# A change to a kernel

A Trainium2 kernel in raw Bass. Each change is traced through the code before it is run; then its result is given, and at the end why.

## The inputs

From the reference program:

~~~python
D_MODEL = 1024
BATCH = 1
SEQ = 128
DEPTH = 2
DEC_BATCH = 1
DEC_SEQ = 256
PAST_LEN = 128
GRID_W = 64
N_MIXERS = 2
EPS = 1e-6
N_MOD = 9
D_FF = 2816
FFN_RES = 0.5
D_RNN = 1280
RG_BLOCKS = 10
RG_BLOCK = D_RNN // RG_BLOCKS
CONV_W = 4
CONV_PAD_L = (CONV_W - 1) // 2
RG_C = 8.0
GLA_HEADS = 4
GLA_QK = D_MODEL // 2
GLA_V = D_MODEL
GLA_DK = GLA_QK // GLA_HEADS
GLA_DV = GLA_V // GLA_HEADS
GLA_RANK = 16
GLA_TAU = 16.0
GLA_CHUNK = 32
GLA_IN = 2 * GLA_QK + 2 * GLA_V + 2 * GLA_RANK
kernel_name = "hybrid_rglru_gla_diffusion_step"
~~~

The reference program's inputs, by name, type and shape:

~~~text
x_prompt: float32 [1, 128, 1024]
x_sample: float32 [1, 256, 1024]
c: float32 [1, 1024]
state_rglru: float32 [1, 1, 2, 1280]
state_gla: float32 [1, 1, 2, 4, 128, 256]
c_ctx: float32 [1024]
ada_w: float32 [2, 1024, 9216]
ada_b: float32 [2, 9216]
norm_g: float32 [2, 3, 1024]
ffn_w_in: float32 [2, 2, 1024, 5632]
ffn_w_out: float32 [2, 2, 2816, 1024]
rg_w_in: float32 [1, 1024, 2560]
rg_conv_w: float32 [1, 4, 1280]
rg_conv_b: float32 [1, 1280]
rg_w_a: float32 [1, 2, 10, 128, 128]
rg_b_a: float32 [1, 2, 1280]
rg_w_i: float32 [1, 2, 10, 128, 128]
rg_b_i: float32 [1, 2, 1280]
rg_lambda: float32 [1, 2, 1280]
rg_w_out: float32 [1, 1280, 1024]
gla_w_in: float32 [1, 1024, 3104]
gla_w_g2: float32 [1, 2, 16, 512]
gla_b_g: float32 [1, 2, 512]
gla_norm: float32 [1, 1024]
gla_w_out: float32 [1, 1024, 1024]
final_norm: float32 [1024]
~~~

## The kernel

This version passes the check below. Parts that the changes do not touch are left out, as marked.

~~~python
from contextlib import ExitStack
import numpy as np
import concourse.bass as bass
from concourse import mybir
F32 = mybir.dt.float32
F32R = mybir.dt.float32r
U8 = mybir.dt.uint8
ACT = mybir.ActivationFunctionType
ALU = mybir.AluOpType
P = 128
D = 1024
DC = D // P
TP, TS = 128, 256
# ... lines 14 to 19 left out
DF = 2816
FC = DF // P
DR = 1280
RC = DR // P
CW = 4
HEADS = 4
# ... lines 26 to 30 left out
LEVELS = [64, 32, 16, 8, 4, 2, 1]
NLEV = len(LEVELS)
XPAD = 1 + TP + 2 + TS + 2
XW = TP + 2 + TS
XGROUPS = [(0, TP, 0), (TP + 2, TS, 1)]
HALF = RC // 2
RING = 4
# ... lines 38 to 46 left out
for _name, _n, _w in PHASES:
    assert _n % RING == 0
    BASE[_name], COUNT[_name] = len(WIDTH), _n
# ... lines 50 to 57 stand in the diff
for _name, _w in [("c", 2 * DC), ("ada_b", 2 * ADA_PER_LAYER), ("norm_g", 6 * DC), ("final_g", DC),
                  ("conv_w", RC * CW), ("conv_b", RC), ("gate_b", 4 * RC), ("lam", 2 * RC), ("h0", 2 * RC),
                  ("gla_b", 2 * HEADS), ("gla_g", DC), ("wz", DC * 2 * RANK), ("ident", P)]:
# ... lines 61 to 63 left out
def build(nc, d):
    ctx = ExitStack()
    def sb(name, shape, dt=F32, scope=None):
        return (scope or ctx).enter_context(nc.sbuf_tensor(name, shape, dt))
    def sem(name):
        return ctx.enter_context(nc.semaphore(name))
    with ctx:
        x = sb("x", [P, DC, T])
        raw = sb("raw", [P, RING, WMAX])
        w_hi_sb = sb("w_hi_sb", [P, RING, WMAX], F32R)
        w_lo_sb = sb("w_lo_sb", [P, RING, WMAX], F32R)
# ... lines 75 to 81 stand in the diff
        eps = sb("eps", [P, 1])
        rgc = sb("rgc", [P, 12, 2 * RC])
        rg_state = sb("rg_state", [P, 2, RC])
# ... lines 85 to 99 left out
        ada_first = sb("ada_first", [P, ADA_START, DC * P], F32, first_scope)
# ... lines 101 to 121 left out
        ga = sb("ga", [P, HALF, XW], F32, rgb_scope)
        gv = sb("gv", [P, HALF, XW], F32, rgb_scope)
        gix = sb("gix", [P, HALF, XW], F32, rgb_scope)
        rgb_scope.close()
# ... lines 126 to 135 stand in the diff
        bl = extra[:, at:at + 4 * HEADS].rearrange("p (h j) -> p h j", h=HEADS)
        ebl = extra[:, at + 4 * HEADS:at + 6 * HEADS].rearrange("p (h j) -> p h j", h=HEADS)
        at += 6 * HEADS
        zt = extra[:, at:at + NT * 2 * RANK].rearrange("p (a b) -> p a b", a=NT)
        at += NT * 2 * RANK
        zT = extra[0:2 * RANK, at:at + T]
        masks = sb("masks", [P, NLEV, P], U8, ctx)
# ... lines 143 to 158 stand in the diff
        conv_b = sm("conv_b")
        lam = sm("lam")
        h0 = sm("h0").rearrange("p (d m) -> p d m", d=2)
# ... lines 162 to 167 left out
        s0 = ada_raw[:, :, :].rearrange("p a b -> p (a b)").rearrange("p (h d v) -> p h d v", h=HEADS, d=2)
        small_loaded = sem("small_loaded")
        masks_loaded = sem("masks_loaded")
        masks_made = sem("masks_made")
        wg2_loaded = sem("wg2_loaded")
        x_loaded = sem("x_loaded")
        s0_loaded = sem("s0_loaded")
# ... lines 175 to 179 left out
        drained = sem("drained")
        ada_loaded = [sem(f"ada_loaded{s}") for s in range(ADA_RING)]
# ... lines 182 to 187 stand in the diff
        pool_seq = sem("pool_seq")
        dve_seq = sem("dve_seq")
# ... lines 190 to 198 left out
        h_ready = sem("h_ready")
# ... lines 200 to 211 left out
        rg_y = sem("rg_y")
# ... lines 213 to 231 left out
        rg_a = sem("rg_a")
        rg_a2 = sem("rg_a2")
# ... lines 234 to 253 left out
        class Seq:
# ... lines 255 to 263 left out
            def step(self, ins):
                self.mark(ins)
                self.wait()
# ... lines 267 to 284 left out
        def _(sp):
            def load_block(src, i, b):
                s = b % RING
                sp.dma_start(raw[:, s, 0:src.shape[2]],
                             src[bass.ds(RING * i + b, 1)].rearrange("a p k -> p (a k)")).then_inc(w_loaded[s], 16)
            def phase(name, src):
                base = BASE[name]
                start = 0 if base else 1
                with sp.Fori(start, COUNT[name] // RING) as i:
                    for b in range(RING):
                        sp.wait_ge(w_split, RING * i + (base + b - RING + 1))
# ... lines 296 to 320 stand in the diff
                sp.wait_ge(h_ready, 8 * 6 + m + 1)
                sp.dma_start(d["y"][:, m, :], y_out[:, m, :]).then_inc(out_done, 16)
            sp.wait_ge(out_done, 16 * DC)
            sp.wait_ge(state_out, 16 * (HEADS + 1))
        @block.gpsimd
        def _(pool):
            seq = Seq(pool, pool_seq)
# ... lines 328 to 332 left out
            def ada_run(first, n):
                with pool.Fori(0, n // ADA_RING) as i:
                    for b in range(ADA_RING):
                        pool.wait_ge(ada_used, ADA_RING * i + (first + b - ADA_RING + 1))
                        pool.wait_ge(consts, 1)
# ... lines 338 to 347 stand in the diff
                        if q:
                            pool.wait_ge(sum_done, q)
                        seq.step(nc.gpsimd.tensor_tensor(ss[:, :], x[:, m, :], x[:, m, :], ALU.mult))
                        continue
                    seq.step(nc.gpsimd.tensor_tensor(sq[:, :], x[:, m, :], x[:, m, :], ALU.mult))
                    add = nc.gpsimd.tensor_tensor(ss[:, :], ss[:, :], sq[:, :], ALU.add)
                    if m == DC - 2:
                        add.then_inc(ss_ready, 1)
                    else:
# ... lines 357 to 377 stand in the diff
                    pool.wait_ge(osum_done, hd)
                nc.gpsimd.tensor_tensor(ss[:, :], qk[:, hd, 0, :], qk[:, hd, 0, :], ALU.mult)
                nc.gpsimd.tensor_tensor(sq[:, :], qk[:, hd, 1, :], qk[:, hd, 1, :], ALU.mult).then_inc(osum, 1)
            for hd in range(HEADS):
# ... lines 382 to 384 left out
                for l, s in enumerate(LEVELS):
# ... lines 386 to 388 left out
                    if n >= 2:
                        pn = n - 2
                        pool.wait_ge(s_done, pn // NLEV * (NLEV + 1) + pn % NLEV + 2)
# ... lines 392 to 405 left out
        def _(pe):
            def tile(out, slot, ks, hi, lo, start, stop, at=0):
                for j, k in enumerate(ks):
# ... lines 409 to 411 left out
                    last = pe.matmul(out, w_lo_sb[:, slot, w], hi[k], start=False,
                                     stop=stop and j == len(ks) - 1)
                return last
# ... lines 415 to 439 stand in the diff
                    pe.wait_ge(consts, 1)
                pe.wait_ge(sq_ready, q + 1)
                for t in range(NT):
                    tok = slice(t * P, (t + 1) * P)
                    pe.matmul(sum_ps[:, t:t + 1], ss[:, tok], ones[:, 0:1], start=True, stop=False)
                    last = pe.matmul(sum_ps[:, t:t + 1], sq_last[:, tok], ones[:, 0:1], start=False, stop=True)
                last.then_inc(sum_done, 1)
                pe.wait_ge(diag_ready, q + 1)
                pe.matmul(rinv, ones[:, :], diag[:, :, :].rearrange("p a b -> p (a b)"), start=True,
                          stop=True).then_inc(rinv_ready, 1)
            def arriving(base, ks, chunks, ready, n0):
# ... lines 451 to 453 left out
                for k in range(early):
                    pe.wait_ge(ready, n0 + k + 1)
                    for b in range(RING):
                        tile(bank[b][:, 0:T], b, [k], *chunks, k == 0, False, k)
# ... lines 458 to 478 stand in the diff
                with pe.Fori(0, n // RING) as i:
                    for b in range(RING):
                        half, t = b % 2, b // 2
                        if half == 0:
                            pe.wait_ge(drained, RING * i + (base + b - 2))
# ... lines 484 to 500 stand in the diff
            pe.wait_ge(drained, base)
            pe.wait_ge(xc_ready, RC)
            for b in range(4):
                pe.wait_ge(w_split, base + b + 1)
                for t in range(RC):
                    g = b * RC + t
                    m = (b // 2) * HALF + t // 2
                    if g >= RING:
# ... lines 509 to 521 stand in the diff
            pe.wait_ge(drained, base)
            arriving(base, range(DC), h_chunks, h_ready, DC * 4)
# ... lines 524 to 531 left out
            for b in range(RING, DC):
                pe.wait_ge(drained, base + b - RING + 1)
                pe.wait_ge(w_split, base + b + 1)
                tile(bank[b % RING][:, 0:T], b % RING, range(DC), *h_chunks, True, True).then_inc(w_used, 1)
# ... lines 536 to 564 left out
            def r_block(b):
# ... lines 566 to 571 left out
                tile(bank[b % 2][:, 0:T], b % RING, range(DC), *h_chunks, True, True).then_inc(w_used, 1)
# ... lines 573 to 665 left out
        def _(act):
            A = nc.scalar.activation
            seq = Seq(act, act_seq)
            def hi_of(n, i=None, per=0):
                s = n % RING
                off = 0 if i is None else i
# ... lines 672 to 679 left out
            def norm_stats(q):
                if q == 0:
                    act.wait_ge(x_loaded, 16)
                    act.wait_ge(consts, 2)
                else:
                    act.wait_ge(x_ready, DC * q)
                A(sq_last[:, :], x[:, DC - 1, :], ACT.Square).then_inc(sq_ready, 1)
                nc.scalar.preload_act_table_set("sqrt_and_others")
                act.wait_ge(sum_done, q + 1)
                A(rstd[:, 0:NT], sum_ps, ACT.Sqrt, bias=eps[:, :], scale=1.0 / D).then_inc(std_ready, 1)
            def norm_apply(q, tables):
                nc.scalar.preload_act_table_set(tables)
                layer, j = layer_of(q)
                for m in range(DC):
                    act.wait_ge(y_ready, DC * q + m + 1)
                    for t0, n, g in GROUPS:
                        shift = mod[:, layer, 3 * j * DC + m, g:g + 1]
                        last = A(col_major(h_hi[:, m, t0:t0 + n], q, n), row_major(tmp_a[:, m % 2, t0:t0 + n], q, n),
                                 ACT.Identity, bias=shift)
                    last.then_inc(hhi_ready, 1)
            def norm(q, tables):
                norm_stats(q)
                norm_apply(q, tables)
            def ffn_in(f):
                base = BASE[f"ffn_in{f}"]
                def turn(i):
                    off = 0 if i is None else i
                    for p in range(2):
                        pp = FC - 2 + p if i is None else p
                        act.wait_ge(w_used, off * RING + (base + 2 * pp + 1))
                        A(tmp_b[:, p, 0:T], bank[2 * p][:, 0:T], ACT.Silu).then_inc(silu_ready, 1)
                        for b in range(2):
                            if i is None:
                                ahead(base + 2 * pp + b)
                            else:
                                hi_of(base + 2 * p + b + RING, i)
                        act.wait_ge(drained, off * RING + (base + 2 * pp + 2))
                        act.wait_ge(consts, 1)
                        out = a_hi[:, pp, :] if i is None else \
                            a_hi[:, bass.ds(i * 2 + p, 1), :].rearrange("p a t -> p (a t)")
                        A(out, tmp_a[:, p, 0:T], ACT.Copy).then_inc(ahi_ready, 1)
                with act.Fori(0, FC // 2 - 1) as i:
                    turn(i)
                turn(None)
# ... lines 724 to 726 left out
            def copy_states(hd):
# ... lines 728 to 730 left out
                A(pst[:, :, :], bank[3][:, :].rearrange("p (a b) -> p a b", a=2), ACT.Copy).then_inc(u_copied, 1)
                act.wait_ge(u_copied, hd + 1)
                act.dma_start(d["gla_state"][hd], pst[:, :, :]).then_inc(state_out, 16)
            def copy_outputs(hd):
                act.wait_ge(o_done, hd + 1)
                for c in range(2):
                    last = A(qk[:, hd, c, :], bank[6 + c][:, 0:T], ACT.Copy)
# ... lines 738 to 756 stand in the diff
            norm(1, "gelu_apprx_tanh_and_others")
            base = BASE["rg_in"]
            for b in range(2 * RC):
# ... lines 760 to 767 left out
                else:
                    act.wait_ge(conv_done, m + 1)
                    A(xc_hi[:, m, :], xc[:, m, :], ACT.Copy).then_inc(xchi_ready, 1)
                ahead(base + b)
            act.wait_ge(drained, BASE["rg_gates"])
            A(gate[:, :, :], gate[:, :, :], ACT.Gelu_apprx_tanh).then_inc(gelu_ready, 1)
            base = BASE["rg_gates"]
            act.wait_ge(rgc_ready, 4)
            for b in range(4):
                half, dr = b // 2, b % 2
                for n in range(HALF):
# ... lines 779 to 783 left out
                    for kind, out in ((0, tmp_a[:, c % 2, :]), (1, gix[:, n, :])):
# ... lines 785 to 789 left out
                        if b and n == 0 and kind == 0:
                            act.wait_ge(rg_y, b)
                        A(out, bank[g % RING][:, 0:XW], ACT.Tanh, bias=rgc[:, kind, col],
                          scale=0.5).then_inc(gate_drained, 1)
                    act.wait_ge(gate_drained, b * RC + 2 * n + 1)
                    A(ga[:, n, :], tmp_a[:, c % 2, :], ACT.Exp, bias=rgc[:, 2, col],
                      scale=rgc[:, 2, col]).then_inc(rg_a, 1)
# ... lines 797 to 799 left out
                act.wait_ge(rg_dve, (b + 1) * HALF)
                A(gv[:, :, :], gv[:, :, :], ACT.Sqrt, scale=0.25).then_inc(rg_sqrt, 1)
                if dr == 1:
                    act.wait_ge(rg_y, b + 1)
                    mm = slice(half * HALF, (half + 1) * HALF)
                    A(xc_hi[:, mm, 0:T], gate[:, mm, :], ACT.Copy).then_inc(rg_yhi, 1)
# ... lines 806 to 812 stand in the diff
            ffn_in(2)
            only_weights("ffn_out2")
# ... lines 815 to 820 left out
            A(zt, bank[4][:, 0:NT * 2 * RANK].rearrange("p (a b) -> p a b", a=NT), ACT.Copy).then_inc(z_copied, 1)
            act.wait_ge(z_done, 2)
            A(zT, bank[5][0:2 * RANK, 0:T], ACT.Copy).then_inc(z_copied, 1)
            for u in range(2 * HEADS):
# ... lines 825 to 831 left out
                A(t, t, ACT.Ln, bias=1.0).then_inc(sp_ready, 1)
                if dr:
                    ahead(BASE["gla_qk"] + RING + hd)
            for s in range(2 * DC):
                for n in (2 * s, 2 * s + 1):
                    hd, l = divmod(n, NLEV + 1)
                    if l:
# ... lines 839 to 841 left out
                        A(e, e, ACT.Exp, scale=1.0 / TAU).then_inc(e_ready, 1)
# ... lines 843 to 873 left out
                if s >= DC:
                    act.wait_ge(w_used, BASE["gla_v"] + s + 1)
                    A(sr[:, s - DC, :], bank[s % 2][:, 0:T], ACT.Copy).then_inc(r_copied, 1)
            copy_states(HEADS - 1)
            act.wait_ge(r_copied, DC)
            A(sr[:, :, :], sr[:, :, :], ACT.Silu).then_inc(osr, 1)
# ... lines 880 to 882 left out
            A(rstd[:, :], osum_ps, ACT.Sqrt, bias=eps[:, :], scale=1.0 / DV).then_inc(ostd, 1)
            for m in range(DC):
                act.wait_ge(og, m + 1)
                A(h_hi[:, m, :], sr[:, m, :], ACT.Copy).then_inc(oghi, 1)
# ... lines 887 to 892 left out
        def _(dve):
            V = nc.vector
            seq = Seq(dve, dve_seq)
            def lo_of(n, i=None):
                s = n % RING
                off = 0 if i is None else i
                w = WIDTH[n]
                dve.wait_ge(w_hi, off * RING + (n + 1))
                V.tensor_tensor(w_lo_sb[:, s, 0:w], raw[:, s, 0:w], w_hi_sb[:, s, 0:w].bitcast(F32),
                                ALU.subtract).then_inc(w_split, 1)
# ... lines 903 to 912 stand in the diff
                seq.step(V.scalar_tensor_tensor(gain[:, q, :, :], mod[:, layer, (3 * j + 1) * DC:(3 * j + 2) * DC, :],
                                                1.0, g, ALU.add, ALU.mult))
            def make_halfgate(f):
                layer, j = f // 2, 2 * (f % 2)
                seq.step(V.tensor_scalar(halfgate[:, f, :, :], mod[:, layer, (3 * j + 2) * DC:(3 * j + 3) * DC, :],
                                         0.5, None, ALU.mult))
            def norm_stats(q):
                dve.wait_ge(std_ready, q + 1)
                seq.step(V.reciprocal(rstd[:, 0:NT], rstd[:, 0:NT]))
                V.tensor_tensor(diag[:, :, :], ident.rearrange("p (a b) -> p a b", a=1).to_broadcast([P, NT, P]),
                                rstd[:, 0:NT].rearrange("p (a b) -> p a b", b=1).to_broadcast([P, NT, P]),
                                ALU.mult).then_inc(diag_ready, 1)
            def norm(q):
                norm_stats(q)
                norm_apply(q)
            def norm_apply(q):
                dve.wait_ge(rinv_ready, q + 1)
                if q == 6:
                    for m in range(DC):
                        V.scalar_tensor_tensor(y_out[:, m, :], x[:, m, :], final_g[:, m:m + 1], rinv,
                                               ALU.mult, ALU.mult).then_inc(h_ready, 1)
                    return
                layer, j = layer_of(q)
                def scaled(m):
                    for t0, n, g in GROUPS:
                        last = V.scalar_tensor_tensor(tmp_a[:, m % 2, t0:t0 + n], x[:, m, t0:t0 + n],
                                                      gain[:, q, m, g:g + 1], rinv[:, t0:t0 + n], ALU.mult, ALU.mult)
                    last.then_inc(y_ready, 1)
                def low(m):
                    dve.wait_ge(hhi_ready, DC * q + m + 1)
                    for t0, n, g in GROUPS:
                        shift = mod[:, layer, 3 * j * DC + m, g:g + 1]
                        last = V.scalar_tensor_tensor(col_major(h_lo[:, m, t0:t0 + n], q, n),
                                                      row_major(tmp_a[:, m % 2, t0:t0 + n], q, n), shift,
                                                      col_major(h_hi[:, m, t0:t0 + n].bitcast(F32), q, n),
                                                      ALU.add, ALU.subtract)
                    last.then_inc(h_ready, 1)
                scaled(0)
                for m in range(DC):
                    if m + 1 < DC:
                        if m:
# ... lines 954 to 961 stand in the diff
                        pp = FC - 2 + p if i is None else p
                        def weights(b):
                            if i is None:
                                ahead(base + 2 * pp + b)
                            else:
                                lo_of(base + 2 * p + b + RING, i)
                        weights(0)
                        dve.wait_ge(silu_ready, off * 2 + (FC * f + pp + 1))
                        dve.wait_ge(w_used, off * RING + (base + 2 * pp + 2))
                        dve.wait_ge(w_split, off * RING + min(base + 2 * pp + RING + 1, BLOCKS))
# ... lines 972 to 981 stand in the diff
            def update_x(m, q, bk, scale_of):
                for t0, n, g in GROUPS:
                    last = V.scalar_tensor_tensor(row_major(x[:, m, t0:t0 + n], q, n),
# ... lines 985 to 991 stand in the diff
                        m = b // 2
                        dve.wait_ge(w_used, base + b + 1)
                        update_x(m, None, m % 2, lambda m, g: halfgate[:, f, m, g:g + 1])
                        n_x[0] += 1
# ... lines 996 to 1001 stand in the diff
                    dve.wait_ge(w_used, base + b + 1)
                    update_x(b, q, b % RING, lambda m, g: mod[:, layer, 5 * DC + m, g:g + 1])
                    n_x[0] += 1
                    dve.wait_ge(x_ready, n_x[0])
                    V.sem_inc(drained, 1)
# ... lines 1007 to 1013 stand in the diff
            V.tensor_scalar(rgc[:, 7, :], rgc[:, 6, :], 1.0, None, ALU.add).then_inc(rgc_ready, 1)
            dve.wait_ge(csil_ready, 2)
            seq.step(V.tensor_tensor(wz_lo[:, :, :], wz, wz_hi[:, :, :].bitcast(F32), ALU.subtract))
# ... lines 1017 to 1023 left out
            seq.step(V.tensor_tensor(rgc[:, 9, :], rgc[:, 9, :], rgc[:, 11, :], ALU.add))
            seq.step(V.tensor_scalar(rgc[:, 2, :], rgc[:, 9, :], -4.0, None, ALU.mult))
            V.tensor_scalar(rgc[:, 3, :], rgc[:, 9, :], -8.0, None, ALU.mult)
# ... lines 1027 to 1041 stand in the diff
            norm(1)
            base = BASE["rg_in"]
            for b in range(2 * RC):
                m = b // 2
                if b % 2 == 0:
# ... lines 1047 to 1050 left out
                    for k in range(1, CW):
                        ins = V.scalar_tensor_tensor(xc[:, m, :], xr[:, k:k + XW], conv_w[:, m, k:k + 1],
# ... lines 1053 to 1057 left out
                    V.sem_inc(drained, 1)
# ... lines 1059 to 1066 left out
            for b in range(4):
                half, dr = b // 2, b % 2
                for n in range(HALF):
# ... lines 1070 to 1072 left out
                    dve.wait_ge(rg_a2, c + 1)
                    V.scalar_tensor_tensor(gix[:, n, :], gix[:, n, :], 1.0, xc[:, m, :], ALU.add, ALU.mult)
                    V.scalar_tensor_tensor(gv[:, n, :], gv[:, n, :], 1.0, tmp_b[:, c % 2, :], ALU.add,
                                           ALU.mult).then_inc(rg_dve, 1)
# ... lines 1077 to 1092 left out
                src = yf[:, :, TP - 1] if dr == 0 else gv[:, :, 0]
                cp = V.tensor_copy(rg_state[:, dr, mm], src)
                if dr == 0:
                    cp.then_inc(rg_y, 1)
# ... lines 1097 to 1105 left out
                                           ALU.mult)
                last.then_inc(rg_y, 1)
                dve.wait_ge(rg_yhi, half + 1)
# ... lines 1109 to 1130 stand in the diff
                dve.wait_ge(w_used, BASE["gla_qk"] + b + 1)
                V.tensor_scalar(qk[:, b // 2, b % 2, :], bank[b % RING][:, 0:T], 1.0 if b % 2 else QSCALE, None,
                                ALU.mult).then_inc(drained, 1)
# ... lines 1134 to 1136 left out
            for hd in range(HEADS):
                take_qk(RING + hd)
                ahead(BASE["gla_qk"] + RING + hd)
                for dr in range(2):
# ... lines 1141 to 1148 left out
                    V.tensor_tensor_scan(bcum[:, hd, dr, back], reset[:, :], lg[:, back], 0.0, ALU.mult,
                                         ALU.add).then_inc(b_ready, 1)
# ... lines 1151 to 1154 left out
            dve.wait_ge(masks_made, 1)
            def merge(n):
# ... lines 1157 to 1160 left out
                if l == 0:
                    if hd == 3:
                        dve.wait_ge(o_done, 1)
                    V.tensor_scalar(buf, ps, 2.0, None, ALU.mult).then_inc(s_drained, 1)
# ... lines 1165 to 1169 left out
            def states_before(hd):
                dve.wait_ge(u_done, hd + 1)
                dve.wait_ge(s0_loaded, 16)
# ... lines 1173 to 1176 left out
            for s in range(2 * DC):
                if s - 1 in STATE_AT:
                    states_before(STATE_AT.index(s - 1))
                for n in (2 * s, 2 * s + 1):
                    hd, l = divmod(n, NLEV + 1)
                    if l:
# ... lines 1183 to 1185 left out
                        V.tensor_tensor(e, e, qk[:, hd, :, :], ALU.mult).then_inc(qkt_ready, 1)
# ... lines 1187 to 1193 left out
                if s in TURN_AT:
# ... lines 1195 to 1199 left out
                    V.tensor_tensor(kbar[:, 2:4, :], kbar[:, 2:4, :], k12, ALU.mult).then_inc(kbar_ready, 1)
                ahead(BASE["gla_v"] + s)
                if s == DC - 1:
# ... lines 1203 to 1207 left out
                    V.sem_inc(drained, DC)
# ... lines 1209 to 1212 left out
            def head_diag(hd):
                V.tensor_tensor(diags[hd % 2], ident.rearrange("p (a b) -> p a b", a=1).to_broadcast([P, NT, P]),
                                rstd[:, hd * NT:(hd + 1) * NT].rearrange("p (a b) -> p a b", b=1
                                                                         ).to_broadcast([P, NT, P]),
                                ALU.mult).then_inc(odiag, 1)
# ... lines 1218 to 1220 left out
            for hd in range(HEADS):
# ... lines 1222 to 1228 left out
                for c in range(2):
                    m = 2 * hd + c
                    V.tensor_tensor(sr[:, m, :], sr[:, m, :], qk[:, hd, c, :], ALU.mult).then_inc(og, 1)
                if hd == HEADS - 1:
                    dve.wait_ge(og, DC)
                    V.sem_inc(drained, DC)
# ... lines 1235 to 1243 left out
def lay_out(i):
    c_ = np.ascontiguousarray
# ... lines 1246 to 1249 left out
    def m_tiles(w, m_first=None):
        k, n = w.shape
# ... lines 1252 to 1258 stand in the diff
            w = i["ffn_w_in"][l, j].reshape(DC, P, 2, FC, P).transpose(3, 2, 1, 0, 4)
            fi.append(w.reshape(2 * FC, P, DC * P))
# ... lines 1261 to 1291 left out
def kernel(**inputs):
# ... lines 1293 to 1306 left out
    c_ = np.ascontiguousarray
    return c_(y[None, :TP]), c_(y[None, TP:]), c_(rg), c_(gla)
~~~

## The check

Each version is built for the chip and then run in the instruction-level simulator with its race detector on. The run must end, and the outputs must be finite and agree with the reference within bounds. A version can fail by a data race, a semaphore race, a deadlock, NaN or inf, wrong values, a read of memory that it has not written, or a refusal by the build. The simulator fills memory that was never written with NaN and refuses most reads of bytes that still belong to an earlier tile.

## Change 1, to the kernel above

~~~diff
--- before.py
+++ after.py
@@ -50,8 +50,11 @@
     WIDTH += [_w] * _n
 BLOCKS = len(WIDTH)
 ADA_PER_LAYER = N_MOD * DC
-ADA_START, ADA_FFN = 2 * DC, 2 * FC
-ADA_GATES = 2 * ADA_PER_LAYER - ADA_START - 2 * ADA_FFN
+ADA_START, ADA_IN, ADA_OUT = 2 * DC, 2 * FC, 2 * DC
+ADA_LAST = 2 * ADA_PER_LAYER - ADA_START - 2 * (ADA_IN + ADA_OUT)
+assert ADA_LAST == DC
+ADA_PE = 6
+ADA_ORDER = [0, 1, 6, 7, 2, 8, 9, 10, 3, 4, 11, 12, 5, 13, 14, 15]
 ADA_RING = 2
 SMALL = {}
 _at = 0
@@ -75,7 +78,9 @@
         ada_raw = sb("ada_raw", [P, ADA_RING, DC * P])
         small = sb("small", [P, SMALL_W])
         csil = sb("csil", [P, DC, 2])
-        mod = sb("mod", [P, 2, ADA_PER_LAYER, 2])
+        mod_all = sb("mod_all", [P, 2 * ADA_PER_LAYER, 2])
+        mod = mod_all[:, :, :].rearrange("p (l j) c -> p l j c", l=2)
+        mod_turn = sb("mod_turn", [P, RING, 2])
         gain = sb("gain", [P, 6, DC, 2])
         halfgate = sb("halfgate", [P, 4, DC, 2])
         ones = sb("ones", [P, P])
@@ -126,10 +131,12 @@
         out_scope = ExitStack()
         y_out = sb("y_out", [P, DC, T], F32, out_scope)
         out_scope.close()
+        mask_in = y_out[:, :, :].rearrange("p m t -> p (m t)")[:, 0:NLEV * P]
         sb("span_all", [P, 2 * DC * T + 2 * FC * T], F32, ctx)
-        extra = sb("extra", [P, HALF * XW], F32, ctx)
+        extra = sb("extra", [P, 2 * D], F32, ctx)
+        crow = extra[:, :].rearrange("p (c k) -> p c k", c=2)
         xpad = extra[:, 0:2 * XPAD].rearrange("p (a b) -> p a b", a=2)
-        yf = extra[:, :].rearrange("p (n t) -> p n t", n=HALF)
+        yf = extra[:, 0:HALF * XW].rearrange("p (n t) -> p n t", n=HALF)
         pst = extra[:, 0:2 * DV].rearrange("p (a b) -> p a b", a=2)
         mst = extra[:, 2 * DV:4 * DV].rearrange("p (a b) -> p a b", a=2)
         at = 4 * DV
@@ -143,16 +150,18 @@
         reset = sb("reset", [P, T], F32, ctx)
         wz_hi = sb("wz_hi", [P, DC, 2 * RANK], F32R, ctx)
         wz_lo = sb("wz_lo", [P, DC, 2 * RANK], F32R, ctx)
-        bank = [ctx.enter_context(nc.psum_tensor(f"bank{i}", [P, 512], F32)) for i in range(8)]
-        ada_ps = [bank[4][:, 0:2 * ADA_PER_LAYER].rearrange("p (j c) -> p j c", c=2),
-                  bank[5][:, 0:2 * ADA_PER_LAYER].rearrange("p (j c) -> p j c", c=2)]
+        bank = [ctx.enter_context(nc.psum_tensor(f"bank{i}", [P, 512], F32)) for i in range(4)]
+        wide = ctx.enter_context(nc.psum_tensor("wide", [P, 1024], F32))
+        bank += [wide[:, 0:512], wide[:, 512:1024]]
+        bank += [ctx.enter_context(nc.psum_tensor(f"bank{i}", [P, 512], F32)) for i in (6, 7)]
+        ada_ps = bank[7][:, 0:2 * ADA_PE].rearrange("p (j c) -> p j c", c=2)
         sum_ps = bank[6][:, 0:NT]
         rinv = bank[6][:, P:P + T]
         def sm(name):
             a, b = SMALL[name]
             return small[:, a:b]
         csm = sm("c").rearrange("p (k c) -> p k c", c=2)
-        ada_b = sm("ada_b").rearrange("p (l j) -> p l j", l=2)
+        ada_b = sm("ada_b")
         norm_g = sm("norm_g").rearrange("p (n k) -> p n k", k=DC)
         final_g = sm("final_g")
         conv_w = sm("conv_w").rearrange("p (m k) -> p m k", k=CW)
@@ -182,6 +191,11 @@
         ada_first_loaded = [sem(f"ada_first_loaded{s}") for s in range(RING)]
         ada_used = sem("ada_used")
         csil_ready = sem("csil_ready")
+        ada_half = sem("ada_half")
+        ada_by_dve = sem("ada_by_dve")
+        turn_taken = sem("turn_taken")
+        crow_loaded = sem("crow_loaded")
+        crow_ready = sem("crow_ready")
         consts = sem("consts")
         mods_ready = sem("mods_ready")
         x_ready = sem("x_ready")
@@ -296,25 +310,29 @@
                         load_block(src, i, b)
             sp.dma_start(small[:, :], d["small"]).then_inc(small_loaded, 16)
             sp.dma_start(x[:, :, :], d["x"]).then_inc(x_loaded, 16)
-            for b in range(RING):
-                load_block(d["ffn_in"][0], 0, b)
+            sp.dma_start(extra[:, :], d["c_row"].to_broadcast([P, 2 * D])).then_inc(crow_loaded, 16)
             per = ADA_START // RING
             for s in range(RING):
                 sp.dma_start(ada_first[:, per * s:per * s + per, :],
                              d["ada_w"][per * s:per * s + per].rearrange("a p k -> p a k")
                              ).then_inc(ada_first_loaded[s], 16)
+            for b in range(RING):
+                load_block(d["ffn_in"][0], 0, b)
             phase("ffn_in0", d["ffn_in"][0])
             phase("ffn_out0", d["ffn_out"][0])
             for name in ("rg_in", "rg_gates", "rg_out"):
                 phase(name, d[name])
             for f in (1, 2):
+                if f == 1:
+                    sp.wait_ge(rg_y, 4)
+                    sp.dma_start(extra[:, :], d["c_row"].to_broadcast([P, 2 * D])).then_inc(crow_loaded, 16)
                 phase(f"ffn_in{f}", d["ffn_in"][f])
-                if f == 1:
-                    sp.wait_ge(ada_used, 2 * ADA_PER_LAYER)
-                    sp.dma_start(ada_raw[:, :, :].rearrange("p a b -> p (a b)"), d["s0"]).then_inc(s0_loaded, 16)
                 phase(f"ffn_out{f}", d["ffn_out"][f])
             for name in ("gla_qk", "gla_v", "gla_r", "gla_out"):
                 phase(name, d[name])
+                if name == "gla_qk":
+                    sp.wait_ge(ada_used, 2 * ADA_PER_LAYER)
+                    sp.dma_start(ada_raw[:, :, :].rearrange("p a b -> p (a b)"), d["s0"]).then_inc(s0_loaded, 16)
             phase("ffn_in3", d["ffn_in"][3])
             phase("ffn_out3", d["ffn_out"][3])
             for m in range(DC):
@@ -338,10 +356,17 @@
                         pool.dma_start(ada_raw[:, b, :],
                                        d["ada_w"][bass.ds(ADA_RING * i + (first + b), 1)].rearrange("a p k -> p (a k)")
                                        ).then_inc(ada_loaded[b], 16)
-            def sum_squares(q):
+            def ada_load(n):
+                pool.wait_ge(ada_used, n - ADA_RING + 1)
+                pool.dma_start(ada_raw[:, n % ADA_RING, :], d["ada_w"][n]).then_inc(ada_loaded[n % ADA_RING], 16)
+            def sum_squares(q, ada=None, per=0):
                 if q == 0:
                     pool.wait_ge(x_loaded, 16)
+                for n in range(per):
+                    ada_load(ada + n)
                 for m in range(DC - 1):
+                    for n in range(per):
+                        ada_load(ada + per * (m + 1) + n)
                     if q:
                         pool.wait_ge(x_ready, DC * (q - 1) + m + 1)
                     if m == 0:
@@ -357,21 +382,19 @@
                         seq.step(add)
             sum_squares(0)
             n_ada = ADA_START
-            ada_run(n_ada, ADA_FFN)
-            n_ada += ADA_FFN
-            sum_squares(1)
-            for c in range(2 * RC):
-                for b in range(ADA_RING):
-                    pool.wait_ge(ada_used, n_ada + ADA_RING * c + b - ADA_RING + 1)
-                    pool.dma_start(ada_raw[:, b, :], d["ada_w"][n_ada + ADA_RING * c + b]).then_inc(ada_loaded[b], 16)
-                pool.wait_ge(rg_a, c + 1)
-                n = c % HALF
-                nc.gpsimd.tensor_tensor(gv[:, n, :], ga[:, n, :], ga[:, n, :], ALU.mult).then_inc(rg_a2, 1)
-            n_ada += ADA_GATES
-            sum_squares(2)
-            ada_run(n_ada, ADA_FFN)
-            for q in (3, 4):
-                sum_squares(q)
+            for q in (1, 2, 3, 4):
+                if q == 2:
+                    for c in range(2 * RC):
+                        pool.wait_ge(rg_a, c + 1)
+                        n = c % HALF
+                        nc.gpsimd.tensor_tensor(gv[:, n, :], ga[:, n, :], ga[:, n, :], ALU.mult).then_inc(rg_a2, 1)
+                    sum_squares(q)
+                elif q == 4:
+                    sum_squares(q, n_ada, 1)
+                else:
+                    ada_run(n_ada, ADA_IN)
+                    sum_squares(q, n_ada + ADA_IN, 2)
+                    n_ada += ADA_IN + ADA_OUT
             def squares(hd):
                 pool.wait_ge(o_copied, hd + 1)
                 if hd:
@@ -415,25 +438,6 @@
             h_chunks = ([h_hi[:, k, :] for k in range(DC)], [h_lo[:, k, :] for k in range(DC)])
             a_chunks = ([a_hi[:, k, :] for k in range(FC)], [a_lo[:, k, :] for k in range(FC)])
             y_chunks = ([xc_hi[:, k, 0:T] for k in range(RC)], [xc_lo[:, k, 0:T] for k in range(RC)])
-            def ada_block(layer, j, b, n):
-                if n is None:
-                    src = ada_first[:, b, :]
-                    pe.wait_ge(ada_first_loaded[b * RING // ADA_START], 16)
-                else:
-                    src = ada_raw[:, b % ADA_RING, :]
-                    pe.wait_ge(ada_loaded[b % ADA_RING], n)
-                for k in range(DC):
-                    last = pe.matmul(ada_ps[layer][:, j, :], src[:, k * P:(k + 1) * P], csil[:, k, :],
-                                     start=k == 0, stop=k == DC - 1)
-                last.then_inc(ada_used, 1)
-            def ada_at(first, i, b):
-                layer = first // ADA_PER_LAYER
-                j = first - layer * ADA_PER_LAYER + b
-                n = 16 * ((first + b - ADA_START) // ADA_RING + 1)
-                if i is None:
-                    ada_block(layer, slice(j, j + 1), b, n)
-                else:
-                    ada_block(layer, bass.ds(RING * i + j, 1), b, i * (16 * RING // ADA_RING) + n)
             def norm(q):
                 pe.wait_ge(ss_ready, q + 1)
                 if q == 0:
@@ -458,21 +462,16 @@
                 pe.wait_ge(ready, n0 + len(ks))
                 for b in range(RING):
                     tile(bank[b][:, 0:T], b, ks[early:], *chunks, False, True, early).then_inc(w_used, 1)
-            def one_tile_blocks(name, chunks, ks, ready, n0, ada=None):
+            def one_tile_blocks(name, chunks, ks, ready, n0):
                 base, n = BASE[name], COUNT[name]
                 if base:
                     pe.wait_ge(drained, base)
                 arriving(base, ks, chunks, ready, n0)
-                if ada is not None:
-                    for b in range(RING):
-                        ada_at(ada, None, b)
                 with pe.Fori(1, n // RING) as i:
                     for b in range(RING):
                         pe.wait_ge(drained, RING * i + (base + b - RING + 1))
                         pe.wait_ge(w_split, RING * i + (base + b + 1))
                         tile(bank[b][:, 0:T], b, ks, *chunks, True, True).then_inc(w_used, 1)
-                        if ada is not None:
-                            ada_at(ada, i, b)
             def ffn_out(name):
                 base, n = BASE[name], COUNT[name]
                 pe.wait_ge(drained, base)
@@ -484,17 +483,20 @@
                         pe.wait_ge(w_split, RING * i + (base + b + 1))
                         tile(bank[t][:, 0:T], b, range(KH * half, KH * half + KH), *a_chunks,
                              half == 0, half == 1).then_inc(w_used, 1)
-            def ffn(f, q, ada=None):
+            def ffn(f, q):
                 norm(q)
-                one_tile_blocks(f"ffn_in{f}", h_chunks, range(DC), h_ready, DC * q, ada)
+                one_tile_blocks(f"ffn_in{f}", h_chunks, range(DC), h_ready, DC * q)
                 pe.wait_ge(a_ready, FC * (f + 1))
                 ffn_out(f"ffn_out{f}")
             pe.wait_ge(csil_ready, 1)
-            for b in range(ADA_START):
-                ada_block(0, slice(b, b + 1), b, None)
-            n_ada = ADA_START
-            ffn(0, 0, n_ada)
-            n_ada += ADA_FFN
+            for n, j in enumerate(ADA_ORDER):
+                if j < ADA_PE:
+                    pe.wait_ge(ada_first_loaded[n * RING // ADA_START], 16)
+                    for k in range(DC):
+                        last = pe.matmul(ada_ps[:, j, :], ada_first[:, n, k * P:(k + 1) * P], csil[:, k, :],
+                                         start=k == 0, stop=k == DC - 1)
+                    last.then_inc(ada_used, 1)
+            ffn(0, 0)
             norm(1)
             one_tile_blocks("rg_in", h_chunks, range(DC), h_ready, DC)
             base = BASE["rg_gates"]
@@ -509,13 +511,8 @@
                         pe.wait_ge(gate_drained, g - RING + 1)
                     last = tile(bank[g % RING][:, 0:XW], b, [0], [xc_hi[:, m, :]], [xc_lo[:, m, :]], True, True, t)
                     last.then_inc(w_used if t == RC - 1 else gate_done, 1)
-                    j = n_ada + g
-                    ada_block(j // ADA_PER_LAYER, slice(j % ADA_PER_LAYER, j % ADA_PER_LAYER + 1), j,
-                              16 * ((j - ADA_START) // ADA_RING + 1))
-            assert ADA_GATES == 4 * RC
-            n_ada += ADA_GATES
             one_tile_blocks("rg_out", y_chunks, range(RC), rg_yready, 0)
-            ffn(1, 2, n_ada)
+            ffn(1, 2)
             ffn(2, 3)
             norm(4)
             base = BASE["gla_qk"]
@@ -738,19 +735,22 @@
                 last.then_inc(o_copied, 1)
             act.wait_ge(small_loaded, 16)
             A(csil[:, :, :], csm, ACT.Silu).then_inc(csil_ready, 1)
+            act.wait_ge(crow_loaded, 16)
+            A(crow, crow, ACT.Silu).then_inc(crow_ready, 1)
             norm_stats(0)
             for n in range(RING):
                 hi_of(n)
             A(wz_hi[:, :, :], wz, ACT.Copy).then_inc(csil_ready, 1)
-            act.dma_start(extra[:, 0:NLEV * P], d["masks"]).then_inc(masks_loaded, 16)
+            act.dma_start(mask_in, d["masks"]).then_inc(masks_loaded, 16)
             act.wait_ge(masks_loaded, 16)
-            A(masks[:, :, :], extra[:, 0:NLEV * P].rearrange("p (a b) -> p a b", a=NLEV), ACT.Copy).then_inc(masks_made, 1)
+            A(masks[:, :, :], mask_in.rearrange("p (a b) -> p a b", a=NLEV), ACT.Copy).then_inc(masks_made, 1)
             A(rgc[:, 5, :], lam, ACT.Abs).then_inc(act_seq, 1)
             seq.n += 1
             seq.wait()
             A(rgc[:, 6, :], rgc[:, 5, :], ACT.Exp, scale=-1.0).then_inc(rgc_ready, 1)
             act.wait_ge(rgc_ready, 2)
             A(rgc[:, 8, :], rgc[:, 7, :], ACT.Ln).then_inc(rgc_ready, 1)
+            act.wait_ge(masks_made, 1)
             norm_apply(0, "silu_and_others")
             ffn_in(0)
             only_weights("ffn_out0")
@@ -806,7 +806,11 @@
             act.wait_ge(rg_y, 4)
             act.dma_start(d["rg_state"], rg_state[:, :, :]).then_inc(state_out, 16)
             only_weights("rg_out")
-            norm(2, "silu_and_others")
+            norm_stats(2)
+            nc.scalar.preload_act_table_set("silu_and_others")
+            act.wait_ge(crow_loaded, 32)
+            A(crow, crow, ACT.Silu).then_inc(crow_ready, 1)
+            norm_apply(2, "silu_and_others")
             ffn_in(1)
             only_weights("ffn_out1")
             norm(3, "silu_and_others")
@@ -903,10 +907,27 @@
             def ahead(n):
                 if n + RING < BLOCKS:
                     lo_of(n + RING)
-            def take_mods(layer, j0, j1, n):
+            def take_mods(j0, j1, n, src=None):
                 dve.wait_ge(ada_used, n)
-                bias = ada_b[:, layer, j0:j1].rearrange("p (j a) -> p j a", a=1).to_broadcast([P, j1 - j0, 2])
-                seq.step(V.tensor_tensor(mod[:, layer, j0:j1, :], ada_ps[layer][:, j0:j1, :], bias, ALU.add))
+                bias = ada_b[:, j0:j1].rearrange("p (j a) -> p j a", a=1).to_broadcast([P, j1 - j0, 2])
+                out = mod_all[:, j0:j1, :]
+                seq.step(V.tensor_tensor(out, out if src is None else src, bias, ALU.add))
+            def ada_block(w, out, n, done, before):
+                if before is not None:
+                    dve.wait_ge(done, before)
+                V.tensor_tensor_reduce(wide[:, :], w, crow[:, 0, :], 1.0, 0.0, ALU.mult, ALU.add,
+                                       accum_out=out[:, 0:1]).then_inc(ada_half, 1)
+                dve.wait_ge(ada_half, n + 1)
+                V.tensor_tensor_reduce(wide[:, :], w, crow[:, 1, :], 1.0, 0.0, ALU.mult, ALU.add,
+                                       accum_out=out[:, 1:2]).then_inc(done, 1)
+            def ada_at(first, b, i=None):
+                n = first + b
+                s = n % ADA_RING
+                off = 0 if i is None else RING * i
+                dve.wait_ge(ada_loaded[s], (0 if i is None else i * (16 * RING // ADA_RING))
+                            + 16 * ((n - ADA_START) // ADA_RING + 1))
+                ada_block(ada_raw[:, s, :], mod_all[:, n, :] if i is None else mod_turn[:, b, :],
+                          off + (n - ADA_PE), ada_used, off + n)
             def make_gain(q):
                 layer, j = layer_of(q)
                 g = norm_g[:, q, :].rearrange("p (k a) -> p k a", a=1).to_broadcast([P, DC, 2])
@@ -954,8 +975,21 @@
                             dve.wait_ge(h_ready, DC * q + m)
                         scaled(m + 1)
                     low(m)
-            def ffn_in(f):
+            def ffn_in(f, ada=None):
                 base = BASE[f"ffn_in{f}"]
+                def ada_part(i, b):
+                    if ada is None:
+                        return
+                    if i is None:
+                        ada_at(ada + ADA_IN - RING, b)
+                        return
+                    if b == 0:
+                        dve.wait_ge(turn_taken, i + (ADA_IN // RING * min(f, 1) + 1))
+                    ada_at(ada, b, i)
+                    if b == RING - 1:
+                        dve.wait_ge(ada_used, RING * i + (ada + RING))
+                        V.tensor_copy(mod_all[:, bass.ds(RING * i + ada, RING), :],
+                                      mod_turn[:, :, :]).then_inc(turn_taken, 1)
                 def turn(i):
                     off = 0 if i is None else i
                     for p in range(2):
@@ -972,10 +1006,14 @@
                         V.tensor_tensor(tmp_a[:, p, 0:T], tmp_b[:, p, 0:T], bank[2 * p + 1][:, 0:T],
                                         ALU.mult).then_inc(drained, 2)
                         weights(1)
+                        ada_part(i, 2 * p)
                         dve.wait_ge(ahi_ready, off * 2 + (FC * f + pp + 1))
                         at = slice(pp, pp + 1) if i is None else bass.ds(i * 2 + p, 1)
                         lo, hi = (b[:, at, :].rearrange("p a t -> p (a t)") for b in (a_lo, a_hi))
                         V.tensor_tensor(lo, tmp_a[:, p, 0:T], hi.bitcast(F32), ALU.subtract).then_inc(a_ready, 1)
+                        ada_part(i, 2 * p + 1)
+                if ada is not None:
+                    V.sem_inc(turn_taken, 1)
                 with dve.Fori(0, FC // 2 - 1) as i:
                     turn(i)
                 turn(None)
@@ -985,7 +1023,7 @@
                                                   col_major(bank[bk][:, t0:t0 + n], q, n), scale_of(m, g),
                                                   row_major(x[:, m, t0:t0 + n], q, n), ALU.mult, ALU.add)
                 last.then_inc(x_ready, 1)
-            def ffn_out(f):
+            def ffn_out(f, ada=None, per=0):
                 base = BASE[f"ffn_out{f}"]
                 for b in range(2 * DC):
                     if b % 2:
@@ -996,6 +1034,8 @@
                         dve.wait_ge(x_ready, n_x[0])
                         V.sem_inc(drained, 2)
                     ahead(base + b)
+                    if per == 2 or (per and b % 2):
+                        ada_at(ada, b * per // 2)
             def mixer_out(name, layer, q):
                 base = BASE[name]
                 for b in range(DC):
@@ -1007,7 +1047,14 @@
                     ahead(base + b)
             n_x = [0]
             dve.wait_ge(small_loaded, 16)
-            norm_stats(0)
+            for n, j in enumerate(ADA_ORDER):
+                if j >= ADA_PE:
+                    if n < ADA_START // RING:
+                        dve.wait_ge(crow_ready, 1)
+                    dve.wait_ge(ada_first_loaded[n * RING // ADA_START], 16)
+                    ada_block(ada_first[:, n, :], mod_all[:, j, :], j - ADA_PE, ada_by_dve, j - ADA_PE or None)
+                if n == 7:
+                    norm_stats(0)
             for n in range(RING):
                 lo_of(n)
             dve.wait_ge(rgc_ready, 1)
@@ -1027,15 +1074,23 @@
             V.tensor_scalar(rgc[:, 4, :], rgc[:, 9, :], 4.0, None, ALU.mult)
             V.tensor_scalar(rgc[:, 0:2, :], sm("gate_b").rearrange("p (a b) -> p a b", a=2), 0.5, None,
                             ALU.mult).then_inc(rgc_ready, 1)
-            take_mods(0, 0, ADA_START, ADA_START)
+            dve.wait_ge(ada_by_dve, ADA_START - ADA_PE)
+            V.sem_inc(ada_used, ADA_START - ADA_PE)
+            take_mods(0, ADA_PE, ADA_START, ada_ps)
+            take_mods(ADA_PE, ADA_START, ADA_START)
             make_gain(0)
             norm_apply(0)
-            ffn_in(0)
-            n_ada = ADA_START + ADA_FFN
-            take_mods(0, ADA_START, n_ada, n_ada)
+            n_ada = ADA_START
+            ffn_in(0, n_ada)
+            take_mods(n_ada, n_ada + ADA_IN, n_ada + ADA_IN)
+            n_ada += ADA_IN
             make_halfgate(0)
             make_gain(1)
-            ffn_out(0)
+            ffn_out(0, n_ada, 2)
+            take_mods(n_ada, n_ada + ADA_OUT, n_ada + ADA_OUT)
+            n_ada += ADA_OUT
+            make_gain(2)
+            make_halfgate(1)
             for j in range(2):
                 last = V.memset(xpad[:, j, :], 0.0)
             seq.step(last)
@@ -1109,22 +1164,24 @@
                 V.tensor_tensor(xc_lo[:, mm, 0:T], gate[:, mm, :], xc_hi[:, mm, 0:T].bitcast(F32),
                                 ALU.subtract).then_inc(rg_yready, HALF)
             V.sem_inc(drained, 4)
-            n_ada = ADA_PER_LAYER
-            take_mods(0, ADA_START + ADA_FFN, ADA_PER_LAYER, n_ada)
-            make_gain(2)
-            make_halfgate(1)
             mixer_out("rg_out", 0, 1)
             norm(2)
-            ffn_in(1)
-            take_mods(1, 0, ADA_PER_LAYER, 2 * ADA_PER_LAYER)
-            for q in (3, 4, 5):
-                make_gain(q)
+            dve.wait_ge(crow_ready, 2)
+            ffn_in(1, n_ada)
+            take_mods(n_ada, n_ada + ADA_IN, n_ada + ADA_IN)
+            n_ada += ADA_IN
+            make_gain(3)
             make_halfgate(2)
-            make_halfgate(3)
-            ffn_out(1)
+            ffn_out(1, n_ada, 2)
+            take_mods(n_ada, n_ada + ADA_OUT, n_ada + ADA_OUT)
+            n_ada += ADA_OUT
+            make_gain(4)
             norm(3)
             ffn_in(2)
-            ffn_out(2)
+            ffn_out(2, n_ada, 1)
+            take_mods(n_ada, 2 * ADA_PER_LAYER, 2 * ADA_PER_LAYER)
+            make_gain(5)
+            make_halfgate(3)
             norm(4)
             dve.wait_ge(consts, 4)
             def take_qk(b):
@@ -1252,7 +1309,11 @@
         return c_(w.reshape(k // P, P, n // P, P).transpose(2, 1, 0, 3).reshape(n // P, P, k))
     x = np.concatenate([i["x_prompt"][0], i["x_sample"][0]], axis=0)
     o = {"x": c_(x.reshape(T, DC, P).transpose(2, 1, 0))}
-    o["ada_w"] = np.concatenate([m_tiles(i["ada_w"][l]) for l in range(2)], axis=0)
+    pe_blocks = m_tiles(i["ada_w"][0][:, 0:ADA_PE * P])
+    dve_blocks = np.swapaxes(i["ada_w"], 1, 2).reshape(2 * ADA_PER_LAYER, P, D)
+    first = [pe_blocks[j] if j < ADA_PE else dve_blocks[j] for j in ADA_ORDER]
+    o["ada_w"] = np.concatenate([np.stack(first), dve_blocks[ADA_START:]], axis=0)
+    o["c_row"] = c_(np.stack([i["c_ctx"], i["c"][0]]).reshape(1, 2 * D))
     fi, fo = [], []
     for l in range(2):
         for j in range(2):
~~~

### Trace

1. Hunks in order.
- Constants: ADA_START=16, ADA_IN=44, ADA_OUT=16, ADA_LAST=8, ADA_PE=6, ADA_ORDER.
- Tensors: `mod` becomes a view of `mod_all`; `mod_turn` is new; `extra` grows to 2048 floats and is viewed as `crow`; `mask_in` sits on `y_out`; banks 4 and 5 become `wide`; `ada_ps` moves to bank 7.
- Five semaphores: `ada_half`, `ada_by_dve`, `turn_taken`, `crow_loaded`, `crow_ready`.
- SP: two `c_row` loads, `ffn_in` loads after `ada_first`, s0 load after `gla_qk`.
- Pool: `ada_load`, with loads mixed into `sum_squares`.
- PE: only 6 modulation blocks left.
- ACT: Silu of `crow` twice, masks through `mask_in`.
- DVE: 138 blocks by `tensor_tensor_reduce`, with `take_mods` re-cut.
- Host: transposed blocks and `c_row`.

2. Counts. 16+2*(44+16)=136, and 144-136=8=DC, so the assert holds. Pool loads are 16..59 (`ada_run`), 60..75 (`sum_squares(1,60,2)`: two first, then 62+2m and 63+2m up to 75), 76..119, 120..135, and 136..143 with per=1. DVE takes 40 in ten loop turns plus 4 in `turn(None)`, then 16 with `b * per // 2`=b, and at the end b//2 on odd b, 0..7. Both sides agree.

3. Load ring. Slot n%2 was last used by block n-2; `ada_load` waits `ada_used` >= n-1, which means blocks 0..n-2 are done. `ada_run(16)` waits 15, 16, 17, the same rule. DVE waits 16*((n-16)//2+1): n=16 gives 16, 17 gives 16 on the other slot, 18 gives 32. Loop turn i adds 32i for 2 loads per slot. Exact.

4. Does `ada_used`, incremented by both PE (6) and DVE (`sem_inc` of 10), leave the wait at 15 ambiguous? If DVE's 10 came first, PE's fifth would satisfy it. DVE reaches the `sem_inc` only after `norm_stats(0)` at n==7, which waits `std_ready`; ACT produces that after `sum_done`, which PE increments in `norm(0)`, after all six blocks in program order. The Trainium skill's TensorE page says matmuls complete in program order. So the value goes 0..6, then 16, and only the jump meets 15. That chain closes it.

5. Can that same `norm_stats(0)` deadlock? PE needs `ada_first_loaded[0..3]`, pure SP loads, and `csil_ready` 1. ACT needs `crow_loaded` 16, also a plain load. Pool's `sum_squares(0)` has per=0. Nothing waits on DVE. No cycle.

6. `ada_half`. DVE blocks in ADA_ORDER are j=6..15 in increasing order at n=2,3,5,6,7,10,11,13,14,15, so `j - ADA_PE` is 0..9. Each waits j-5 for its own first half. For n=16 the wait is 11, the eleventh; in loop turn i, 4i+n-6+1. Right. The first block has `before` None and later ones wait for all previous blocks, so the WAW on `wide` is ordered. `crow_ready` is awaited at n=2 and 3, before the first read.

7. Operands. Both inputs are SBUF [P,1024] fp32 starting at partition 0, the output is fp32 PSUM over two whole banks, and the accumulator goes to SBUF. The PSUM page allows 4-byte VectorE writes; its one-bank limit is stated for a matmul. Bank users: `arriving` and loops use 0..3, `ffn_out` 0..1, gates g%4, sums 6. Banks 4 and 5 are next used for the `zt` product, after `norm(4)`; DVE has passed `take_mods(..., 144)` by then, which waits every block. No bank conflict is left. Bank 7 holds six [P,2] groups, each closed before the next starts, so clearing bits loses nothing.

8. `turn_taken`. f=0: `sem_inc` gives 1, and turn i waits i+1 with i copies done. f=0 leaves 11; f=1 makes 12 and waits i+12. Right. The copy waits `ada_used` 4i+ada+4, all four blocks of the turn.

9. Is the copy of turn 9 ordered before `take_mods(16,60,60)`, which never waits `turn_taken`? The DVE page warns that its drain alone does not make a same-engine read-after-write safe. Here, however, `ada_used` reaching 60 needs the last reduce, four blocks issued after the copy on a strict FIFO engine. Completion of a later DVE instruction is also what `last.then_inc(x_ready, 1)` relies on for two group writes. The wait therefore covers the copy, and many intervening instructions separate them.

10. Are modulations taken before use? gain 0: 8..15 (shift 0..7), within 16. halfgate 0: 16..23; gain 1: 32..39; mixer gate 40..47: within 60. gain 2: 56..63, halfgate 1: 64..71: within 76. gain 3: 80..87, halfgate 2: 88..95: within 120. gain 4: 104..111, gate 112..119: within 120. gain 5: 128..135, halfgate 3: 136..143: after 144. All closed, each through `seq.step`.

11. `extra`. First `crow` is read until block 75; `take_mods` waits 76 before the `xpad` memset. The second load waits `rg_y` 4: two dr=0 copies and two dr=1 `last` writes. After that, the printed remainder reads `gate`, not `yf`; lines 1097 to 1105 are partly left out. ACT waits `crow_loaded` 32, applies Silu, and DVE waits `crow_ready` 2 before `ffn_in(1, ...)`. GLA views of `extra` are written after `norm(4)`, when `crow` is finished.

12. Does SP's new wait on `rg_y` starve anyone? rg_out's second four loads need splits of rg_out 0..3, which come from the gates phase ahead. Gates need no `ffn_in1` block. The s0 wait at 144 stands after `gla_qk`, whose loads suffice for `ffn_out2`'s `ahead` (up to gla_qk block 3). No cycle.

13. `mask_in` on `y_out`. Could the mask DMA overwrite `ada_first` while DVE still reads it? The scope bases are left out. If both begin at one base, 896 floats lie inside slot 0 (1024 floats), which is a PE block (ADA_ORDER[0]=0), and ACT issues the DMA after `sum_done`, past the PE reads. If it lies on `h_hi`, `act.wait_ge(masks_made, 1)` precedes `norm_apply(0)`. Both layouts close.

14. Pool loads inside `sum_squares(1,60,2)`: at m=1 loads 64 and 65 wait `ada_used` 63 and 64, after m=0's work on `x_ready` 1. DVE gives `x_ready` 1 at b=1, and needs load 64 only at b=4. Last trip m=6 needs `ada_used` 74 and `x_ready` 7; DVE block 73 runs at b=13, where x_ready 7 is given first. No cycle. With per=1, load 143 waits 142, DVE block 141 at b=11. Fine.

15. Host. `swapaxes` gives rows of output channel by k, so partition p of block j dots w[:, j*128+p] with silu(c). Rows c_ctx then c match column 0 and 1 of the group index as far as printed. Growth in SBUF is 472 bytes for `extra` plus 32 for `mod_turn`; the total cannot be formed.

16. Weighing. No fault survived. The riskiest new access is the two-bank `wide` write together with the copied `mod_turn` values; it is closed by `dve.wait_ge(done, before)` and `take_mods`' wait on `ada_used`. Left over are unseen builder details of `tensor_tensor_reduce` and the small space growth. The forecast is a pass.

Verdict before the run: it passes the check (chance of passing: 77 in 100).

### Result

The version passed the check.

## Why change 1 passed

A near version failed with a data race:

~~~text
RaceCondition: Single-core race (core 0)
WRITE(wide) without proper synchronization with prior op WRITE(wide) which is DVE instruction #1, but this WRITE is only synchronized with DVE instructions through #0.
Prior Instruction I-6323 : DVE TENSOR_TENSOR_REDUCE wait:S[ada_first_loaded0]>=16 out=[dt.float32@wide_set:[[1024, 128], [1, 1024]], dt.float32@mod_all_set+12:[[288, 128], [1, 1]]] in=[dt.float32@ada_first_set+2048:[[16384, 128], [1, 1024]], dt.float32@extra_set:[[2048, 128], [1, 1024]], 0, 1] isa_opcode=174 verify=True op_name=TENSOR_TENSOR_REDUCE rd1_en=True subdim=0 shape=CustomDveShape.TTSS imm2=0.0 row=1 perf_max=0 stateful=False 
[cut]
~~~

From that version to this one (the hunks that bear on the fault; 3 others are left out):

~~~diff
--- before.py
+++ after.py
@@ -191,4 +192,7 @@
         ada_used = sem("ada_used")
         csil_ready = sem("csil_ready")
+        ada_half = sem("ada_half")
+        ada_by_dve = sem("ada_by_dve")
+        turn_taken = sem("turn_taken")
         crow_loaded = sem("crow_loaded")
         crow_ready = sem("crow_ready")
@@ -909,22 +913,20 @@
                 out = mod_all[:, j0:j1, :]
                 seq.step(V.tensor_tensor(out, out if src is None else src, bias, ALU.add))
-            def ada_block(w, j):
-                for c in range(2):
-                    last = V.tensor_tensor_reduce(wide[:, :], w, crow[:, c, :], 1.0, 0.0, ALU.mult, ALU.add,
-                                                  accum_out=mod_all[:, j, c:c + 1])
-                last.then_inc(ada_used, 1)
+            def ada_block(w, out, n, done, before):
+                if before is not None:
+                    dve.wait_ge(done, before)
+                V.tensor_tensor_reduce(wide[:, :], w, crow[:, 0, :], 1.0, 0.0, ALU.mult, ALU.add,
+                                       accum_out=out[:, 0:1]).then_inc(ada_half, 1)
+                dve.wait_ge(ada_half, n + 1)
+                V.tensor_tensor_reduce(wide[:, :], w, crow[:, 1, :], 1.0, 0.0, ALU.mult, ALU.add,
+                                       accum_out=out[:, 1:2]).then_inc(done, 1)
             def ada_at(first, b, i=None):
                 n = first + b
                 s = n % ADA_RING
+                off = 0 if i is None else RING * i
                 dve.wait_ge(ada_loaded[s], (0 if i is None else i * (16 * RING // ADA_RING))
                             + 16 * ((n - ADA_START) // ADA_RING + 1))
-                if i is None:
-                    ada_block(ada_raw[:, s, :], n)
-                else:
-                    for c in range(2):
-                        out = mod_all[:, bass.ds(RING * i + n, 1), c:c + 1].rearrange("p a c -> p (a c)")
-                        last = V.tensor_tensor_reduce(wide[:, :], ada_raw[:, s, :], crow[:, c, :], 1.0, 0.0,
-                                                      ALU.mult, ALU.add, accum_out=out)
-                    last.then_inc(ada_used, 1)
+                ada_block(ada_raw[:, s, :], mod_all[:, n, :] if i is None else mod_turn[:, b, :],
+                          off + (n - ADA_PE), ada_used, off + n)
             def make_gain(q):
                 layer, j = layer_of(q)
@@ -1042,5 +1053,5 @@
                         dve.wait_ge(crow_ready, 1)
                     dve.wait_ge(ada_first_loaded[n * RING // ADA_START], 16)
-                    ada_block(ada_first[:, n, :], j)
+                    ada_block(ada_first[:, n, :], mod_all[:, j, :], j - ADA_PE, ada_by_dve, j - ADA_PE or None)
                 if n == 7:
                     norm_stats(0)
@@ -1064,4 +1075,6 @@
             V.tensor_scalar(rgc[:, 0:2, :], sm("gate_b").rearrange("p (a b) -> p a b", a=2), 0.5, None,
                             ALU.mult).then_inc(rgc_ready, 1)
+            dve.wait_ge(ada_by_dve, ADA_START - ADA_PE)
+            V.sem_inc(ada_used, ADA_START - ADA_PE)
             take_mods(0, ADA_PE, ADA_START, ada_ps)
             take_mods(ADA_PE, ADA_START, ADA_START)
~~~

The weakest place is `wide`. Every `tensor_tensor_reduce` writes the whole of `wide[:, :]`, although only `accum_out` is kept, so any two of them overlap.

The near version issued both columns of a block in one loop and put `then_inc` only on the second. Its message names the prior write I-6323: `mod_all_set+12` is 2*6+0, `ada_first_set+2048` is slot 2 and `extra_set` starts at row 0. That is block j=6, column 0. The second write is not named in the printed part of the message; likely it is column 1 of the same block, which waited on nothing from column 0. The message states the rule: that write was synchronized with DVE only through #0, and the prior write was #1.

The passing version puts `.then_inc(ada_half, 1)` on the first reduce and `dve.wait_ge(ada_half, n + 1)` before the second. Between blocks, `dve.wait_ge(done, before)` does the same, on `ada_by_dve` for the ten first blocks and on `ada_used` afterwards. With n = j-6, block 6 waits for 1; block 16 waits for 11 halves and, before that, for `ada_used` 16.

`wide` is only scratch here, so the run does not show harm on a chip; that is not run.

The trace in hindsight. The forecast was right. Step 6 decided it: it counted `ada_half` as j-5 for the first ten blocks and 11 for block 16, and found the writes of `wide` ordered. Step 16 credits only `dve.wait_ge(done, before)` and the `take_mods` wait; the near run shows that the `ada_half` wait inside a block matters as well.

Step 13 rests on left-out scope bases, and step 11 partly on left-out lines that read or write `extra`. The pass settles, for the simulator, the builder's acceptance of the two-bank reduce and the space that step 16 left open.

To carry over. To carry over, when DVE repeats an instruction whose full-size output is scratch, check that every pair of consecutive writes to that scratch has a wait or an explicit drain between them, including the two inside one block.
